# A change to a kernel

A Trainium2 kernel in Tile. Each change is traced through the code before it is run; then its result is given, and at the end why.

## The inputs

From the reference program:

~~~python
D_MODEL = 1024
BATCH = 1
SEQ = 1024
DEPTH = 1
DEC_BATCH = 8
DEC_SEQ = 4
PAST_LEN = 2048
PAGE_SIZE = 128
HEAD_DIM = 64
N_HEADS = D_MODEL // HEAD_DIM
N_CHUNK_HEADS = N_HEADS // 2
N_ATTN_HEADS = N_HEADS - N_CHUNK_HEADS
N_KV_HEADS = 2
Q_PER_KV = N_ATTN_HEADS // N_KV_HEADS
CHUNK_WIDTH = N_CHUNK_HEADS * HEAD_DIM
ATTN_WIDTH = N_ATTN_HEADS * HEAD_DIM
KV_WIDTH = N_KV_HEADS * HEAD_DIM
IN_WIDTH = 2 * CHUNK_WIDTH + ATTN_WIDTH + 2 * KV_WIDTH
SPLITS = (CHUNK_WIDTH, 2 * CHUNK_WIDTH, 2 * CHUNK_WIDTH + ATTN_WIDTH, 2 * CHUNK_WIDTH + ATTN_WIDTH + KV_WIDTH)
CHUNK = 128
WINDOW = 128
D_FF = 4 * D_MODEL
EPS = 1e-6
ATTN_SCALE = HEAD_DIM ** -0.5
kernel_name = 'hymba_chunkmlp_swa_sink_step'
_drawn_inputs = setup_inputs
def setup_inputs(seed: int = 0) -> dict:
    key = jax.random.key(seed)
    ks = jax.random.split(key, 20)
    f32 = jnp.float32
    win = min(WINDOW, PAST_LEN)
    nrm = lambda k, shape: jax.random.normal(k, shape, f32)
    return {
        'x_prompt': nrm(ks[0], (BATCH, SEQ, D_MODEL)),
        'x_sample': nrm(ks[1], (DEC_BATCH, DEC_SEQ, D_MODEL)),
        'cache_win_k': nrm(ks[2], (DEPTH, DEC_BATCH, win, N_KV_HEADS, HEAD_DIM)),
        'cache_win_v': nrm(ks[3], (DEPTH, DEC_BATCH, win, N_KV_HEADS, HEAD_DIM)),
        'w_in': nrm(ks[4], (DEPTH, D_MODEL, IN_WIDTH)) * D_MODEL ** -0.5,
        'g_pre_mix': 1.0 + 0.05 * nrm(ks[5], (DEPTH, D_MODEL)),
        'ln_v_g': 1.0 + 0.05 * nrm(ks[6], (DEPTH, CHUNK_WIDTH)),
        'ln_v_b': 0.02 * nrm(ks[7], (DEPTH, CHUNK_WIDTH)),
        'w_spatial': nrm(ks[8], (DEPTH, N_CHUNK_HEADS, CHUNK, CHUNK)) * 0.5 * CHUNK ** -0.5,
        'b_spatial': 1.0 + 0.1 * nrm(ks[9], (DEPTH, N_CHUNK_HEADS, CHUNK)),
        'attn_sinks': 0.5 * nrm(ks[10], (DEPTH, N_KV_HEADS, Q_PER_KV)),
        'g_out_chunk': 1.0 + 0.05 * nrm(ks[11], (DEPTH, CHUNK_WIDTH)),
        'g_out_attn': 1.0 + 0.05 * nrm(ks[12], (DEPTH, ATTN_WIDTH)),
        'w_o': nrm(ks[13], (DEPTH, CHUNK_WIDTH + ATTN_WIDTH, D_MODEL)) * (CHUNK_WIDTH + ATTN_WIDTH) ** -0.5,
        'g_post_mix': 1.0 + 0.05 * nrm(ks[14], (DEPTH, D_MODEL)),
        'g_pre_ffn': 1.0 + 0.05 * nrm(ks[15], (DEPTH, D_MODEL)),
        'w_up': nrm(ks[16], (DEPTH, D_MODEL, D_FF)) * D_MODEL ** -0.5,
        'w_down': nrm(ks[17], (DEPTH, D_FF, D_MODEL)) * D_FF ** -0.5,
        'g_post_ffn': 1.0 + 0.05 * nrm(ks[18], (DEPTH, D_MODEL)),
    }
def setup_inputs(seed=0):
    import zlib
    import numpy as np
    out = dict(_drawn_inputs(seed))
    spreads = {}
    factors = {'ln_v_b': 2.851}
    for name, (base, spread) in spreads.items():
        noise = np.random.default_rng([zlib.crc32(name.encode()), seed]).standard_normal(out[name].shape)
        drawn = base * np.exp(spread * noise) if base else spread * noise
        out[name] = __import__('jax').numpy.asarray(drawn.astype(out[name].dtype))
    for name, factor in factors.items():
        out[name] = (out[name] * factor).astype(out[name].dtype)
    return out
~~~

## The kernel

This version passes the check below. Parts that the changes do not touch are left out, as marked.

~~~python
from contextlib import ExitStack
import concourse.bass as bass
import concourse.tile as tile
from concourse import mybir
from concourse.masks import make_identity
from concourse._compat import with_exitstack
F32 = mybir.dt.float32
F32R = mybir.dt.float32r
BF16 = mybir.dt.bfloat16
AF = mybir.ActivationFunctionType
ALU = mybir.AluOpType
PSUM = bass.MemoryType.PSUM
DRAM = bass.MemoryType.DRAM
P = 128
D = 1024
KT = D // P
NCH = 8
S = NCH * P
NB = 8
L = 4
NS = NB * L
T = S + NS
HD = 64
NQ = 4
DFF = 4096
NFT = DFF // P
FB = 4
NFB = NFT // FB
EPS = 1e-6
GC = 0.7978845608028654
GA = 0.044715
TB = [(0, NS + 3 * P), (NS + 3 * P, 3 * P), (NS + 6 * P, 2 * P)]
TBT = [(NCH, 0, 1, 2), (3, 4, 5), (6, 7)]
GB = 4
@with_exitstack
def hymba_step(ctx: ExitStack, tc: tile.TileContext, a: dict):
    nc = tc.nc
    vec, act, pool, pe = nc.vector, nc.scalar, nc.gpsimd, nc.tensor
    def load(out, in_):
        tc.keep_in_program_order(nc.sync.dma_start(out=out, in_=in_))
    deferred = []
    def store(out, in_):
        deferred.append((out, in_))
    def flush():
        for out, in_ in deferred:
            tc.keep_in_program_order(nc.scalar.dma_start(out=out, in_=in_))
        deferred.clear()
    def mm(out, lhsT, rhs, start, stop):
        tc.keep_in_program_order(pe.matmul(out, lhsT, rhs, start=start, stop=stop))
    def transpose(out, in_, n):
        tc.keep_in_program_order(pe.transpose(out, in_, ident[:n, :n]))
    const = ctx.enter_context(tc.tile_pool(name="const", bufs=1))
    small = ctx.enter_context(tc.tile_pool(name="small", bufs=3))
    hpool = ctx.enter_context(tc.tile_pool(name="hpool", bufs=1))
    wpool = ctx.enter_context(tc.tile_pool(name="wpool", bufs=16))
    stage = ctx.enter_context(tc.tile_pool(name="stage", bufs=3))
    psum = ctx.enter_context(tc.tile_pool(name="psum", bufs=4, space=PSUM))
    dpool = ctx.enter_context(tc.tile_pool(name="dpool", bufs=1, space=DRAM))
    ident = const.tile([P, P], F32, name="ident")
    make_identity(nc, ident)
    neghalf = const.tile([P, GB], F32, name="neghalf")
    vec.memset(neghalf, -0.5)
    g_mix = const.tile([P, KT], F32, name="g_mix")
    g_out = const.tile([P, KT], F32, name="g_out")
    rstd1 = const.tile([P, NCH + 1], F32, name="rstd1")
    hT_hi = hpool.tile([P, KT, T], F32R, name="hT_hi")
    hT_lo = hpool.tile([P, KT, T], F32R, name="hT_lo")
    pcm = ExitStack()
    spool = pcm.enter_context(tc.tile_pool(name="spool", bufs=1))
    sT = spool.tile([P, KT, 2 * NS], F32R, name="sT")
    merged_d = dpool.tile([T, D], F32, name="merged_d")
    x2_d = dpool.tile([T, D], F32, name="x2_d")
    kv_d = dpool.tile([NS, 2 * P], F32, name="kv_d")
    order = [NCH] + list(range(NCH))
    def rows(t):
        return NS if t == NCH else P
    def cols(t):
        return slice(0, NS) if t == NCH else slice(NS + t * P, NS + (t + 1) * P)
    def prow(t):
# ... lines 80 to 89 stand in the diff
    def rms_scale(out, ssq, width, eps):
        ms = small.tile([P, GB], F32, name="ms")
        r, n = ssq.shape
        vec.tensor_scalar(ms[:r, :n], ssq, 1.0 / width, eps, ALU.mult, ALU.add)
        pool.tensor_tensor(out, ms[:r, :n], neghalf[:r, :n], ALU.pow)
    def rms_scale2(out, ms2):
        ms = small.tile([P, GB], F32, name="ms")
        r = ms2.shape[0]
        vec.scalar_tensor_tensor(ms[:r, 0:1], ms2[:, 0:1], EPS, ms2[:, 1:2], ALU.add, ALU.add)
        pool.tensor_tensor(out, ms[:r, 0:1], neghalf[:r, 0:1], ALU.pow)
    def raw_load(src, shape):
        raw = stage.tile([P, D], F32, name="raw")
        v = raw if len(shape) == 2 else raw.rearrange("p (a b) -> p a b", a=shape[1])
        v = v if len(shape) > 2 else v[:, :shape[1]]
        load(v, src)
        return v
    def unit():
        return wpool.tile([P, 2, 512], F32R, name="w")
    def zbank():
        return psum.tile([P, 512], F32, name="z")
    def tbank():
        return psum.tile([P, 512], F32, name="t")
    TERMS = ((0, 0), (0, 1), (1, 0))
    def gemm3(pss, lhs, rhs):
        n = len(lhs)
        for k in range(n):
            for i, (p, q) in enumerate(TERMS):
                for ps, rk in zip(pss, rhs[k]):
                    mm(ps, lhs[k][p], rk[q], k == 0 and i == 0, k == n - 1 and i == 2)
                yield
    def gemm2(pss, lhs, rhs):
        n = len(lhs)
        for k in range(n):
            for i in range(2):
                for ps, rk in zip(pss, rhs[k]):
                    mm(ps, lhs[k], rk[i], k == 0 and i == 0, k == n - 1 and i == 1)
                yield
    def gemm_x(t, pss, rhs):
        if t == NCH:
            return gemm2([ps[:2 * NS] for ps in pss], [sT[:, k] for k in range(KT)], rhs)
        c = cols(t)
        return gemm3(pss, [(hT_hi[:, k, c], hT_lo[:, k, c]) for k in range(KT)], rhs)
    def fold(t, ps):
        if t != NCH:
            return ps
        f = stage.tile([P, D], F32, name="raw")
        n = ps.shape[1]
        act.copy(f[:NS, 512:512 + n], ps[NS:2 * NS])
        vec.tensor_tensor(f[:NS, :n], ps[:NS], f[:NS, 512:512 + n], ALU.add)
        return f[:, :n]
    def run(g, n=None):
        if n is None:
            for _ in g:
                pass
        else:
            for _ in range(n):
                if next(g, g) is g:
                    return
    def chain(*gs):
        for g in gs:
            yield from g
    def hl(tile_, *idx):
# ... lines 152 to 164 stand in the diff
            load(xT[:, :, :r], a["xT_sample"] if t == NCH else a["xT_prompt"][t])
# ... lines 166 to 178 stand in the diff
            vec.tensor_scalar(rs8[:r], rs, -HD ** -0.5, None, ALU.mult)
            return rs, rs8
        wq, wkv = [], []
        def load_qkv():
            for k in range(KT):
                if k % 2 == 0:
                    raw = raw_load(a["w_qkv"][k * P:(k + 1) * P, :], [P, 768])
                else:
                    raw = sp.tile([P, NK], F32, name="sc", bufs=2)[:, 0:768]
                    load(raw, a["w_qkv"][k * P:(k + 1) * P, :])
                gain = g_mix[:, k:k + 1]
                w = unit()
                split(w[:, 0], w[:, 1], raw[:, 0:512], gain)
                wq.append(w)
                if k % 2 == 0:
                    w = unit()
                ws = slice((k % 2) * 256, (k % 2) * 256 + 256)
                w = w if k % 2 == 0 else wkv_t[-1]
                if k % 2 == 0:
                    wkv_t.append(w)
                split(w[:, 0, ws], w[:, 1, ws], raw[:, 512:768], gain)
                wkv.append((w[:, 0, ws], w[:, 1, ws]))
        wkv_t = []
        class Proj:
# ... lines 203 to 208 stand in the diff
                yield from gemm_x(self.t, [self.zq, self.zk], [[hl(wq[k]), wkv[k]] for k in range(KT)])
# ... lines 210 to 215 stand in the diff
                self.kvn = qp.tile([P, 256], F32, name="kvn")
# ... lines 217 to 222 stand in the diff
                    transpose(tq[:, j * r:(j + 1) * r], self.qn[:r, j, :], r)
                transpose(tk[:, 0:r], self.kvn[:r, 0:P], r)
                self.qT = qp.tile([P, 2, NQ * P], F32R, name="qT")
                split(self.qT[:, 0, 0:NQ * r], self.qT[:, 1, 0:NQ * r], tq[:, 0:NQ * r])
                if t < NCH:
                    split(kT_hi[:, prow(t)], kT_lo[:, prow(t)], tk[:, 0:P])
                else:
                    split(cT_hi[:, NB * P:NK], cT_lo[:, NB * P:NK], tk[:, 0:NS])
                v = self.kvn[:r, P:2 * P]
                if t < NCH:
                    self.v = qp.tile([P, 2, 2, HD], F32R, name="v", bufs=4)
                    split(self.v[:, :, 0], self.v[:, :, 1], v.rearrange("p (k d) -> p k d", k=2))
                    if t == NCH - 1:
# ... lines 236 to 242 stand in the diff
            junk = qp.tile([P, 512], BF16, name="junk", bufs=1)
            ssq = small.tile([P, 1], F32, name="ssqb")
            act.activation(junk[:r], on[:r], AF.Square, accum_out=ssq[:r])
            rb = small.tile([P, 1], F32, name="rb")
            rms_scale(rb[:r], ssq[:r], 512, EPS)
            vec.tensor_scalar(on[:r], on[:r], rb[:r], None, ALU.mult)
            store(merged_d[cols(t), 512:1024], on[:r])
        def inverse_sum(nsink, nm, lsum, n):
            e = small.tile([P, 8], F32, name="esink")
            vec.tensor_tensor(e[:, :n], nm, nsink, ALU.subtract)
            act.activation(e[:, :n], e[:, :n], AF.Exp)
            rz = small.tile([P, 8], F32, name="rz")
# ... lines 255 to 260 stand in the diff
            NK = NB * P + NS
            slope_s = sp.tile([P, 2], F32, name="slope_s")
            nsink_s = sp.tile([P, 2], F32, name="nsink_s")
            prepare(NCH)
            load_qkv()
            cur = Proj(NCH)
            prepare(0)
            cur.scales = stats(NCH)
            load(slope_s, a["slope_sample"])
            load(nsink_s, a["sink_sample"])
            load(nsink_b, a["sinks_b"])
            pool.tensor_scalar(nsink_s, nsink_s, -1.0, 0.0, ALU.mult, ALU.add)
            pool.tensor_scalar(nsink_b, nsink_b, -1.0, 0.0, ALU.mult, ALU.add)
# ... lines 274 to 283 stand in the diff
            kraw = raw_load(a["kT_cache"], [P, NB * P])
            split(cT_hi[:, 0:NB * P], cT_lo[:, 0:NB * P], kraw)
# ... lines 286 to 299 stand in the diff
            scs = [sp.tile([P, NK], F32, name="sc", bufs=2) for _ in range(2)]
            nms = [small.tile([P, 4], F32, name="m_s") for _ in range(2)]
            cuts = [(0, 512), (512, 512), (NB * P, NS)]
            for i, (c0, n) in enumerate(cuts):
                ps = [tbank() for _ in range(2)]
                gs = []
                for kv in range(2):
                    rr = slice(kv * HD, (kv + 1) * HD)
                    gs.append(gemm3([ps[kv][:, 0:n]], [(cur.qT[rr, 0, 0:qn], cur.qT[rr, 1, 0:qn])],
                                    [[(cT_hi[rr, c0:c0 + n], cT_lo[rr, c0:c0 + n])]]))
                for _ in TERMS:
                    for g in gs:
                        next(g)
                for kv in range(2):
                    vec.scalar_tensor_tensor(scs[kv][:, c0:c0 + n], dist_s[:, c0:c0 + n], slope_s[:, kv:kv + 1],
                                             ps[kv][:, 0:n], ALU.mult, ALU.add)
                    vec.tensor_reduce(nms[kv][:, i:i + 1], scs[kv][:, c0:c0 + n], mybir.AxisListType.X, ALU.min)
            run(bg, 26)
            lsums, rzs = [], []
            for kv in range(2):
                vec.tensor_copy(nms[kv][:, 3:4], nsink_s[:, kv:kv + 1])
                nm = small.tile([P, 1], F32, name="nm_s")
                vec.tensor_reduce(nm, nms[kv], mybir.AxisListType.X, ALU.min)
                lsum = small.tile([P, 1], F32, name="l_s")
                act.activation(scs[kv], scs[kv], AF.Exp, scale=-1.0, bias=nm, accum_out=lsum)
                rz = inverse_sum(nsink_s[:, kv:kv + 1], nm, lsum, 1)
                vec.tensor_scalar(scs[kv], scs[kv], rz[:, 0:1], None, ALU.mult)
            for kv in range(2):
                rr = slice(kv * HD, (kv + 1) * HD)
                pT = sp.tile([P, 2, (NB + 1) * P], F32R, name="pT")
                for b0 in range(0, NB + 1, 4):
                    nb = min(4, NB + 1 - b0)
                    kk = NS if b0 == NB else P
                    tp = tbank()
                    for b in range(b0, b0 + nb):
                        transpose(tp[:kk, (b - b0) * P:(b - b0 + 1) * P], scs[kv][:, b * P:b * P + kk], P)
                    bb = slice(b0 * P, (b0 + nb) * P)
                    split(pT[:kk, 0, bb], pT[:kk, 1, bb], tp[:kk, 0:nb * P])
# ... lines 338 to 354 stand in the diff
                    transpose(tp[:NS, j * P:(j + 1) * P], oT[:, j, :], P)
                on = qp.tile([P, 512], F32, name="on")
                vec.tensor_copy(on[:NS], tp[:NS])
                store_b(NCH, on)
            run(bg, 2)
            tail()
            tail = None
            flush()
# ... lines 363 to 401 stand in the diff
                nm = small.tile([P, 8], F32, name="m")
                lsum = small.tile([P, 8], F32, name="lsum")
                scs, lhs, rhs = [], [[], []], [[], []]
                for kv in range(2):
                    scs.append(cp.tile([P, NQ, 2 * P], F32, name="sc", bufs=3))
                for jj in range(2):
                    ps = [tbank().rearrange("p (j c) -> p j c", j=2) for _ in range(2)]
                    for j2 in range(2):
                        js = slice((2 * jj + j2) * P, (2 * jj + j2 + 1) * P)
                        gs = []
                        for kv in range(2):
                            rr = slice(kv * HD, (kv + 1) * HD)
                            gs.append(gemm3([ps[kv][:, j2, 0:nk]], [(cur.qT[rr, 0, js], cur.qT[rr, 1, js])],
                                            [[(kT_hi[rr, k0:k0 + nk], kT_lo[rr, k0:k0 + nk])]]))
                        for _ in TERMS:
                            for g in gs:
                                next(g)
                    for kv in range(2):
                        for j2 in range(2):
                            j = 2 * jj + j2
                            h = kv * NQ + j
                            vec.tensor_tensor_reduce(
                                scs[kv][:, j, 0:nk], ps[kv][:, j2, 0:nk], bias[:, h, 2 * P - nk:2 * P], 1.0,
# ... lines 425 to 434 stand in the diff
                        tp = tbank()
                        for j in range(NQ):
                            transpose(tp[:, j * P:(j + 1) * P], scs[kv][:, j, blk * P:(blk + 1) * P], P)
                        pT = cp.tile([P, 2, 512], F32R, name="pT", bufs=3)
                        split(pT[:, 0, :], pT[:, 1, :], tp)
# ... lines 440 to 462 stand in the diff
                        transpose(tp[:, j * P:(j + 1) * P], oT[:, j, :], P)
                    on = qp.tile([P, 512], F32, name="on")
                    vec.tensor_tensor(on.rearrange("p (j k d) -> p j k d", j=NQ, k=2),
                                      tp.rearrange("p (j k d) -> p j k d", j=NQ, k=2),
                                      rz.rearrange("p (k j) -> p j k", k=2).unsqueeze(3)
                                      .to_broadcast([P, NQ, 2, HD]), ALU.mult)
                    store_b(t, on)
                before = cur
            run(bg)
            tail()
# ... lines 473 to 480 stand in the diff
        load(ln_g, a["ln_g"].to_broadcast([P, 512]))
        load(ln_b, a["ln_b"].to_broadcast([P, 512]))
        bs = gp.tile([P, 8], F32, name="bs")
        bs_s = gp.tile([NS, 8], F32, name="bs_s")
        load(bs, a["bs"])
        load(bs_s, a["bs_sample"])
        load(g_out, a["g_out"])
        wsm = gp.tile([NS, 8, L], F32, name="wsm")
        load(wsm, a["wsT_sample"])
        wss = gp.tile([NS, 8, NB, L], F32, name="wss")
        pool.tensor_copy(wss, wsm.unsqueeze(2).to_broadcast([NS, 8, NB, L]))
        pool.affine_select(wss, wss, [[0, 8], [L, NB], [1, L]], ALU.is_ge, 0.0, base=0, channel_multiplier=-1)
        pool.affine_select(wss, wss, [[0, 8], [-L, NB], [0, L]], ALU.is_ge, 0.0, base=0, channel_multiplier=1)
        wss_hl = gp.tile([NS, 2, 8, NS], F32R, name="wss_hl")
        wsr = raw_load(a["wsT"], [P, 8, P])
        pool.affine_select(wsr, wsr, [[0, 8], [1, P]], ALU.is_ge, 0.0, base=0, channel_multiplier=-1)
        ws_hl = gp.tile([P, 2, 8, P], F32R, name="ws_hl")
        wo = []
        def load_wo(ks):
            for k in ks:
                raw = raw_load(a["w_o"][k * P:(k + 1) * P, :], [P, D])
                for h in range(2):
                    w = unit()
                    split(w[:, 0], w[:, 1], raw[:, h * 512:(h + 1) * 512], g_out[:, k:k + 1])
# ... lines 505 to 510 stand in the diff
        def transpose_split(hi, lo, src, r):
            for h in range(2):
                tp = tbank()
                for k in range(4):
                    transpose(tp[:, k * r:(k + 1) * r], src[:r, (4 * h + k) * P:(4 * h + k + 1) * P], r)
                split(hi[:, 4 * h:4 * h + 4, :], lo[:, 4 * h:4 * h + 4, :],
                      tp[:, 0:4 * r].rearrange("p (k c) -> p k c", k=4))
        def merge_transpose(t, mg):
            c = cols(t)
            if t == NCH:
# ... lines 521 to 533 stand in the diff
            ng, r = len(grp), rows(grp[0])
            s_hl, b_ = (wss_hl, bs_s) if ng == 1 else (ws_hl, bs)
            for g0 in range(0, 8, 2):
                ps = tbank().rearrange("p (g c d) -> p g c d", g=2, c=GB)
                for g in (g0, g0 + 1):
                    gs = slice(g * HD, (g + 1) * HD)
                    run(gemm3([ps[:r, g - g0, 0:ng, :]], [hl(s_hl, g)], [[hl(vb[:r], slice(0, ng), gs)]]))
                if bg is not None:
                    run(bg, 2)
                for g in (g0, g0 + 1):
                    gs = slice(g * HD, (g + 1) * HD)
                    vec.scalar_tensor_tensor(ub[:r, 0:ng, gs], ps[:r, g - g0, 0:ng, :], b_[:, g:g + 1],
                                             ub[:r, 0:ng, gs], ALU.add, ALU.mult)
            ssq = small.tile([P, GB], F32, name="ssqa")
            for i in range(ng):
                junk = up.tile([P, 512], BF16, name="junk", bufs=1)
                act.activation(junk[:r], ub[:r, i, :], AF.Square, accum_out=ssq[:r, i:i + 1])
            ra = small.tile([P, GB], F32, name="ra")
            rms_scale(ra[:r, :ng], ssq[:r, :ng], 512, 4.0 * EPS)
            for i in range(ng):
# ... lines 554 to 619 stand in the diff
        zo, g = proj_o(NCH)
        gate(*pending, g)
        flush()
        run(g)
    with ExitStack() as pcx:
        mp = pcx.enter_context(tc.tile_pool(name="mp", bufs=2))
        gcp = pcx.enter_context(tc.tile_pool(name="gcp", bufs=1))
        g_post = gcp.tile([P, D], F32, name="g_post")
        g_ffn = gcp.tile([P, D], F32, name="g_ffn")
        def pair(src):
            raw = raw_load(src, [P, D])
            ws = []
            for i in range(2):
                w = unit()
                split(w[:, 0], w[:, 1], raw[:, i * 512:(i + 1) * 512])
                ws.append(w.rearrange("p s (k c) -> p s k c", k=4))
            return ws
        def post(t, zo, xr):
            r = rows(t)
            c = cols(t)
            ssq2 = small.tile([P, 2], F32, name="ssqo")
            for h in range(2):
                junk = mp.tile([P, D], BF16, name="junk", bufs=1)
                act.activation(junk[:r, 0:512], zo[h][:r], AF.Square, scale=D ** -0.5, accum_out=ssq2[:r, h:h + 1])
            ro = small.tile([P, 1], F32, name="ro")
            rms_scale2(ro[:r], ssq2[:r])
            x2 = mp.tile([P, D], F32, name="x2")
            for h in range(2):
                hs = slice(h * 512, (h + 1) * 512)
                vec.scalar_tensor_tensor(x2[:r, hs], zo[h][:r], ro[:r], g_post[:r, hs], ALU.mult, ALU.mult)
            vec.tensor_tensor(x2[:r], x2[:r], xr[:r], ALU.add)
            store(x2_d[c, :], x2[:r])
            junk = mp.tile([P, D], BF16, name="junk", bufs=1)
            sx = small.tile([P, 1], F32, name="sx")
            act.activation(junk[:r], x2[:r], AF.Square, accum_out=sx[:r])
            r2 = small.tile([P, 1], F32, name="r2")
            rms_scale(r2[:r], sx[:r], D, EPS)
# ... lines 657 to 664 left out
        mg = mg1
        hns = []
        for i, t in enumerate(order):
# ... lines 668 to 670 left out
            if i > 0:
# ... lines 672 to 674 left out
                if i + 1 < len(order):
                    merge_transpose(order[i + 1], mg)
                    if i + 2 < len(order):
                        mg = merge_load(order[i + 2], mgp, "mg")
# ... lines 679 to 691 left out
    with ExitStack() as pf:
# ... lines 693 to 696 left out
        def up_part(f, ws, c0, n):
            ps = zbank()
# ... lines 699 to 704 left out
        def up_tiles(fts, ntb, first=None):
# ... lines 706 to 713 left out
        def down_one(b, fs, w, d, c0, n):
            ps = zbank()
# ... lines 716 to 721 left out
        class Finish:
# ... lines 723 to 725 left out
                self.x2 = stage.tile([P, D], F32, name="raw")
# ... lines 727 to 738 left out
            def scale(self):
# ... lines 740 to 755 left out
        for b in range(NFB):
            last = b + 1 == NFB
            nxt = [] if last else up_tiles([(b + 1) * FB], 3)
            ws = []
# ... lines 760 to 807 left out
def _layout(inp):
# ... lines 809 to 816 left out
    vc = inp["cache_win_v"][0].reshape(NB, P, P)
# ... lines 818 to 825 left out
    dist = P + q_ - k_
    ok = (dist >= 0) & (dist <= P)
    BIG = 1e30
    dist = np.where(ok, dist, BIG).astype(f32)
# ... lines 830 to 880 left out
    for i, (name, shape, _) in enumerate(_OUTS):
# ... lines 882 to 886 left out
~~~

## The check

Each version is built for the chip and then run in the instruction-level simulator with its race detector on. The run must end, and the outputs must be finite and agree with the reference within bounds. A version can fail by a data race, a semaphore race, a deadlock, NaN or inf, wrong values, a read of memory that it has not written, or a refusal by the build. The simulator fills memory that was never written with NaN and refuses most reads of bytes that still belong to an earlier tile. Tile gives a tile its slot at its first write; tiles of one tag take their slots in the order in which the code first writes them, while other ready work may be reordered; a deadlock over slots is found when the kernel is built. The race detector takes semaphore waits and drains, with what follows from them, as order. Queue order serves between TensorE's matmuls and transposes, except in the row-tile case below; on another engine it does not order a compute instruction's write after an earlier compute instruction's read, whatever the distance. It also counts as data races, when nothing orders them, two engines on one PSUM bank and 32-partition quadrant, reads included; two matmuls from different row tiles of one tiling mode into one bank and quadrant; and two Pool instructions in which different Q7 cores both read or both write the same 16 partitions, the cores being counted from each operand's start partition. A wait on an engine's compute instruction covers its earlier compute instructions. Most reads of SBUF or PSUM bytes last written under another tensor's name are refused, padding included.

## Change 1, to the kernel above

~~~diff
--- before.py
+++ after.py
@@ -80,10 +80,10 @@
         return slice(t * P, (t + 1) * P)
     def x_rows(t):
         return a["x_sample"] if t == NCH else a["x_prompt"][prow(t), :]
-    def split(hi, lo, src, scale=None):
+    def split(hi, lo, src, scale=None, pin=lambda i: i):
         if scale is None:
-            act.copy(hi, src)
-            vec.tensor_tensor(lo, src, hi.bitcast(F32), ALU.subtract)
+            pin(act.copy(hi, src))
+            pin(vec.tensor_tensor(lo, src, hi.bitcast(F32), ALU.subtract))
         else:
             act.activation(hi, src, AF.Copy, scale=scale)
             vec.scalar_tensor_tensor(lo, src, scale, hi.bitcast(F32), ALU.mult, ALU.subtract)
@@ -152,13 +152,14 @@
         return tile_[(slice(None), 0) + idx], tile_[(slice(None), 1) + idx]
     load(g_mix, a["g_mix"])
     with ExitStack() as pa:
+        kvp = pa.enter_context(tc.tile_pool(name="kvp", bufs=1))
         xp = pa.enter_context(tc.tile_pool(name="xp", bufs=2))
         qp = pa.enter_context(tc.tile_pool(name="qp", bufs=2))
-        kvp = pa.enter_context(tc.tile_pool(name="kvp", bufs=1))
         kT_hi = kvp.tile([P, S], F32R, name="kT_hi")
         kT_lo = kvp.tile([P, S], F32R, name="kT_lo")
         nsink_b = kvp.tile([P, 2, NQ], F32, name="nsink_b")
-        def prepare(t):
+        bias = kvp.tile([P, 8, 2 * P], F32, name="bias")
+        def prepare(t, pin=lambda i: i):
             r = rows(t)
             c = cols(t)
             xT = xp.tile([P, KT, P], F32, name="xT")
@@ -166,13 +167,13 @@
             if t == NCH:
                 split(sT[:, :, :NS], sT[:, :, NS:], xT[:, :, :r])
             else:
-                split(hT_hi[:, :, c], hT_lo[:, :, c], xT)
-        def stats(t):
+                split(hT_hi[:, :, c], hT_lo[:, :, c], xT, pin=pin)
+        def stats(t, pin=lambda i: i):
             r = rows(t)
             xn = stage.tile([P, D], F32, name="raw")
             load(xn[:r], x_rows(t))
             ssq = small.tile([P, 1], F32, name="ssq")
-            act.activation(xn[:r], xn[:r], AF.Square, accum_out=ssq[:r])
+            pin(act.activation(xn[:r], xn[:r], AF.Square, accum_out=ssq[:r]))
             rs = rstd1[:r, t:t + 1]
             rms_scale(rs, ssq[:r], D, EPS)
             rs8 = small.tile([P, 1], F32, name="rs8")
@@ -203,6 +204,7 @@
             def __init__(self, t):
                 self.t = t
                 self.r = rows(t)
+                self.evacuated = self.transposed = False
             def gemm(self):
                 self.zq = zbank()
                 self.zk = zbank()[:, 0:256]
@@ -210,6 +212,7 @@
             def evac(self):
                 r = self.r
                 rs, rs8 = self.scales
+                self.evacuated = True
                 zq, zk = fold(self.t, self.zq), fold(self.t, self.zk)
                 self.qn = qp.tile([P, NQ, P], F32, name="qn", bufs=1)
                 act.activation(self.qn[:r], zq[:r].rearrange("p (j c) -> p j c", j=NQ), AF.Copy, scale=rs8[:r])
@@ -217,6 +220,7 @@
                 vec.tensor_scalar(self.kvn[:r], zk[:r], rs, None, ALU.mult)
             def transposes(self):
                 r, t = self.r, self.t
+                self.transposed = True
                 tk = tbank()
                 tq = tbank()
                 for j in range(NQ):
@@ -236,7 +240,7 @@
                         store(a["win_k_prompt"], self.kvn[:, 0:P])
                         store(a["win_v_prompt"], self.kvn[:, P:2 * P])
                 else:
-                    split(vc[0:NS, NB, :, 0], vc[0:NS, NB, :, 1], v.rearrange("p (k d) -> p k d", k=2))
+                    split(vcs[2][0:NS, 0, :, 0], vcs[2][0:NS, 0, :, 1], v.rearrange("p (k d) -> p k d", k=2))
                     store(kv_d, self.kvn[0:NS])
         def store_b(t, on):
             r = rows(t)
@@ -255,6 +259,33 @@
             vec.tensor_tensor(rz[:, :n], e[:, :n], lsum, ALU.add)
             vec.reciprocal(rz[:, :n], rz[:, :n])
             return rz
+        def load_half(ws, name, k0=0, k1=KT):
+            for k in range(k0, k1, 2):
+                raw = raw_load(a[name][k * P:(k + 2) * P, :].rearrange("(k p) c -> p k c", k=2), [P, 2, 512])
+                for i in range(2):
+                    w = unit()
+                    split(w[:, 0], w[:, 1], raw[:, i], g_mix[:, k + i:k + i + 1])
+                    ws.append(w)
+        def proj_uv(t, ws):
+            z = zbank()
+            return z, gemm_x(t, [z], [[hl(w)] for w in ws])
+        projs = [Proj(t) for t in range(NCH)]
+        wv_, wu_, zvs = [], [], {}
+        def background():
+            for p in projs[1:]:
+                yield from p.gemm()
+                if p.t > 1 and not projs[p.t - 1].transposed:
+                    projs[p.t - 1].transposes()
+                p.evac()
+            for t in (NCH, 0, 1):
+                zvs[t], g = proj_uv(t, wv_)
+                yield from g
+        def reach(t):
+            while not projs[t].evacuated:
+                next(bg)
+            if not projs[t].transposed:
+                projs[t].transposes()
+        FILL = [[4,4,4,2,0]]+[[3,3,3,2,0]]*4+[[2,3,3,2,0]]+[[3,4,3,0,3]]+[[2,4,4,4,8]]
         tail = None
         with ExitStack() as ps_:
             sp = ps_.enter_context(tc.tile_pool(name="sp", bufs=1))
@@ -274,10 +305,11 @@
             run(cur.gemm())
             cT_hi = sp.tile([P, NK], F32R, name="cT_hi")
             cT_lo = sp.tile([P, NK], F32R, name="cT_lo")
-            vc = sp.tile([P, NB + 1, 2, 2, HD], F32R, name="vc")
+            vcs = [unit().rearrange("p a (b k h d) -> p (a b) k h d", b=2, k=2, h=2) for _ in range(2)]
+            vcs.append(sp.tile([P, 1, 2, 2, HD], F32R, name="vc"))
             dist_s = sp.tile([P, NK], F32, name="dist_s")
             cur.evac()
-            nxt = Proj(0)
+            nxt = projs[0]
             bg = nxt.gemm()
             run(bg, 4)
             cur.transposes()
@@ -286,14 +318,18 @@
             load(dist_s, a["dist_sample"])
             vraw = raw_load(a["v_cache"].rearrange("b c d -> c b d"), [P, NB, P])
             vraw = vraw.rearrange("p b (k d) -> p b k d", k=2)
-            split(vc[:, 0:NB, :, 0], vc[:, 0:NB, :, 1], vraw)
+            for i in range(2):
+                split(vcs[i][:, :, :, 0], vcs[i][:, :, :, 1], vraw[:, 4 * i:4 * i + 4])
             prepare(1)
             nxt.scales = stats(0)
+            dist = raw_load(a["dist_prompt"], [P, 2 * P])
+            for h in range(8):
+                pool.tensor_scalar(bias[:, h, :], dist, 2.0 ** -(h + 1), 0.0, ALU.mult, ALU.add)
             run(bg)
             nxt.evac()
-            nx2, proj2 = Proj(1), Proj(2)
-            bg = chain(nx2.gemm(), proj2.gemm())
+            projs[1].scales = stats(1)
             prepare(2)
+            bg = background()
             qn = NQ * NS
             oT = sp.tile([P, NQ, NS], F32, name="oT")
             kcnt = [P] * NB + [NS]
@@ -338,17 +374,17 @@
                 run(bg, 2)
                 po = tbank()
                 run(gemm2([po[:, 0:P]],
-                          [vc[:kcnt[b], b, kv].rearrange("p h d -> p (h d)") for b in range(NB + 1)],
+                          [vcs[b // 4][:kcnt[b], b % 4, kv].rearrange("p h d -> p (h d)") for b in range(NB + 1)],
                           [[hl(pT[:kcnt[b]], slice(b * P, (b + 1) * P))] for b in range(NB + 1)]))
                 ol = qp.tile([P, 512], BF16, name="junk", bufs=1).bitcast(F32)
                 act.copy(ol[0:HD, 0:P], po[HD:P, 0:P])
                 vec.tensor_tensor(oT[rr].rearrange("p j c -> p (j c)"), po[0:HD, 0:P], ol[0:HD, 0:P], ALU.add)
                 if kv == 0:
                     nxt.transposes()
-                    nx2.scales = stats(1)
-                    nx2.evac()
                 else:
-                    nx2.transposes()
+                    projs[2].scales = stats(2)
+                    prepare(3)
+                    reach(1)
             def tail(oT=oT):
                 tp = tbank()
                 for j in range(NQ):
@@ -363,39 +399,11 @@
             run(bg, 2)
         with ExitStack() as pc:
             cp = pc.enter_context(tc.tile_pool(name="cp", bufs=1))
-            bias = cp.tile([P, 8, 2 * P], F32, name="bias")
-            dist = raw_load(a["dist_prompt"], [P, 2 * P])
-            for h in range(8):
-                pool.tensor_scalar(bias[:, h, :], dist, 2.0 ** -(h + 1), 0.0, ALU.mult, ALU.add)
-            before, projs = None, {0: nxt, 1: nx2, 2: proj2}
-            def load_half(name):
-                ws = []
-                for k in range(0, KT, 2):
-                    raw = raw_load(a[name][k * P:(k + 2) * P, :].rearrange("(k p) c -> p k c", k=2), [P, 2, 512])
-                    for i in range(2):
-                        w = unit()
-                        split(w[:, 0], w[:, 1], raw[:, i], g_mix[:, k + i:k + i + 1])
-                        ws.append(w)
-                return ws
-            def proj_uv(t, ws):
-                z = zbank()
-                return z, gemm_x(t, [z], [[hl(w)] for w in ws])
+            before = None
             for t in range(NCH):
-                cur, nxt = projs[t], projs.get(t + 2)
-                if t + 2 < NCH:
-                    if t > 0:
-                        nxt = projs[t + 2] = Proj(t + 2)
-                        bg = nxt.gemm()
-                    nxt.scales = stats(t + 2)
-                    if t + 3 < NCH:
-                        prepare(t + 3)
-                elif t + 2 == NCH:
-                    wv_ = load_half("w_v")
-                    zv0, bg = proj_uv(NCH, wv_)
-                else:
-                    wu_ = load_half("w_u")
-                    zu0, bg = proj_uv(NCH, wu_)
+                cur = projs[t]
                 nblk = 1 if t == 0 else 2
+                F = FILL[min(t, len(FILL) - 1)]
                 k0 = (t + 1 - nblk) * P
                 nk = nblk * P
                 oT = cp.tile([P, NQ, P], F32, name="oT", bufs=1)
@@ -425,10 +433,22 @@
                                 nsink_b[:, kv, j:j + 1], ALU.add, ALU.min, nm[:, h:h + 1])
                             act.activation(scs[kv][:, j, 0:nk], scs[kv][:, j, 0:nk], AF.Exp, scale=-1.0,
                                            bias=nm[:, h:h + 1], accum_out=lsum[:, h:h + 1])
-                    run(bg, 2 if t == 0 else 2)
+                    run(bg, F[0])
+                if t + 3 < NCH:
+                    projs[t + 3].scales = stats(t + 3, tc.keep_in_program_order)
+                    if t + 4 < NCH:
+                        prepare(t + 4, tc.keep_in_program_order)
+                if t in (2, 4):
+                    load_half(wv_, "w_v", t - 2, t)
+                elif t == 5:
+                    load_half(wv_, "w_v", 4)
+                elif t == 6:
+                    load_half(wu_, "w_u", 0, 4)
+                elif t == 7:
+                    load_half(wu_, "w_u", 4)
                 if tail:
                     tail()
-                run(bg, 4 if t == 0 else 4)
+                run(bg, F[1])
                 for kv in range(2):
                     rr = slice(kv * HD, (kv + 1) * HD)
                     for blk in range(nblk):
@@ -440,23 +460,21 @@
                         v = (cur if blk == nblk - 1 else before).v
                         lhs[kv].append(v[:, kv].rearrange("p h d -> p (h d)"))
                         rhs[kv].append([hl(pT)])
-                        run(bg, 3 if t == 0 else 4)
+                        run(bg, F[2])
                 rz = inverse_sum(nsink_b.rearrange("p k j -> p (k j)"), nm, lsum, 8)
                 flush()
-                run(bg, 4 if nxt is None else None)
-                if nxt:
-                    nxt.evac()
+                run(bg, F[3])
                 for kv in range(2):
                     rr = slice(kv * HD, (kv + 1) * HD)
-                    po = zbank()
+                    po = tbank() if t in (6, 7) else zbank()
                     run(gemm2([po], lhs[kv], rhs[kv]))
                     ol = cp.tile([P, 512], F32, name="ol", bufs=2)
                     act.copy(ol[0:HD], po[HD:P])
                     vec.tensor_tensor(oT[rr].rearrange("p j c -> p (j c)"), po[0:HD], ol[0:HD], ALU.add)
-                    if kv == 0 and nxt:
-                        nxt.transposes()
-                    elif nxt is None:
-                        run(bg, 8)
+                    if kv == 0 and t + 2 < NCH:
+                        reach(t + 2)
+                    else:
+                        run(bg, F[4])
                 def tail(t=t, oT=oT, rz=rz):
                     tp = tbank()
                     for j in range(NQ):
@@ -473,8 +491,9 @@
             flush()
     with ExitStack() as pb:
         mgp = pcm.enter_context(tc.tile_pool(name="mgp", bufs=2))
+        zp = pb.enter_context(tc.tile_pool(name="zp", bufs=2))
+        gp = pb.enter_context(tc.tile_pool(name="gp", bufs=1))
         up = pb.enter_context(tc.tile_pool(name="up", bufs=2))
-        gp = pb.enter_context(tc.tile_pool(name="gp", bufs=1))
         ubp = pb.enter_context(tc.tile_pool(name="ubp", bufs=2))
         ln_g = gp.tile([P, 512], F32, name="ln_g")
         ln_b = gp.tile([P, 512], F32, name="ln_b")
@@ -505,6 +524,7 @@
                     wo.append(w)
         def merge_load(t, p, tag):
             r = rows(t)
+            flush()
             mg = p.tile([P, D], F32, name=tag)
             load(mg[:r], merged_d[cols(t), :])
             return mg
@@ -521,13 +541,16 @@
                 transpose_split(sT[:, :, :NS], sT[:, :, NS:], mg, NS)
             else:
                 transpose_split(hT_hi[:, :, c], hT_lo[:, :, c], mg, P)
-        def gelu2(out, ps, rs, r):
-            z = up.tile([P, 512], F32, name="z")
-            act.activation(z[:r], ps[:r], AF.Copy, scale=rs)
-            w = up.tile([P, 512], F32, name="gw")
-            act.activation(w[:r], ps[:r], AF.Square, scale=rs)
-            vec.tensor_scalar(w[:r], w[:r], GA, 1.0, ALU.mult, ALU.add)
-            vec.tensor_tensor(w[:r], w[:r], z[:r], ALU.mult)
+        rstd1g = gp.tile([P, NCH + 1], F32, name="rstd1g")
+        vec.tensor_scalar(rstd1g[:, 0:NCH], rstd1[:, 0:NCH], GA ** 0.5, None, ALU.mult)
+        vec.tensor_scalar(rstd1g[:NS, NCH:], rstd1[:NS, NCH:], GA ** 0.5, None, ALU.mult)
+        def gelu2(out, ps, t):
+            r = rows(t)
+            z = zp.tile([P, 512], F32, name="z")
+            act.activation(z[:r], ps[:r], AF.Copy, scale=rstd1[:r, t:t + 1])
+            w = zp.tile([P, 512], F32, name="gw")
+            act.activation(w[:r], ps[:r], AF.Square, scale=rstd1g[:r, t:t + 1])
+            vec.scalar_tensor_tensor(w[:r], w[:r], 1.0, z[:r], ALU.add, ALU.mult)
             act.activation(w[:r], w[:r], AF.Tanh, scale=GC)
             vec.scalar_tensor_tensor(out, w[:r], 1.0, z[:r], ALU.add, ALU.mult)
         def gate(grp, ub, vb, bg=None):
@@ -554,66 +577,74 @@
                 vec.tensor_scalar(ub[:r, i, :], ub[:r, i, :], ra[:r, i:i + 1], None, ALU.mult)
             rng = slice(cols(grp[0]).start, cols(grp[-1]).stop)
             store(merged_d[rng, 0:512].rearrange("(i p) c -> p i c", i=ng), ub[:r])
-        groups = [[NCH]] + [list(range(g0, g0 + GB)) for g0 in range(0, NCH, GB)]
-        pending = None
-        for gi, grp in enumerate(groups):
-            ng = len(grp)
-            ub = (up if ng == 1 else ubp).tile([P, ng, 512], F32, name="ub%d" % ng, bufs=1 if ng == 1 else 2)
-            vb = up.tile([P, 2, ng, 512], F32R, name="vb%d" % ng, bufs=1)
-            if gi == 2:
-                mg = merge_load(NCH, mgp, "mg")
-            for i, t in enumerate(grp):
-                r = rows(t)
-                if t == NCH:
-                    zv = fold(NCH, zv0)
-                else:
-                    zv, g = proj_uv(t, wv_)
-                    run(g)
-                flush()
-                if pending and gi == 2:
-                    gate(*pending)
-                    pending = None
-                vn = up.tile([P, 512], F32, name="vn")
-                gelu2(vn[:r], zv, rstd1[:r, t:t + 1], r)
-                st = small.tile([P, 6], F32, name="st")
-                vec.bn_stats(st[:r], vn[:r])
-                mv = small.tile([P, 2], F32, name="mv")
-                vec.bn_aggr(mv[:r], st[:r])
-                rv = small.tile([P, 1], F32, name="rv")
-                rms_scale(rv[:r], mv[:r, 1:2], 1.0, 4.0 * EPS)
-                vec.tensor_scalar(vn[:r], vn[:r], mv[:r, 0:1], rv[:r], ALU.subtract, ALU.mult)
-                vec.tensor_tensor(vn[:r], vn[:r], ln_g[:r], ALU.mult)
-                vec.tensor_tensor(vn[:r], vn[:r], ln_b[:r], ALU.add)
-                if t == NCH:
-                    store(a["chunk_v_sample"], vn[:r])
-                elif t == NCH - 1:
-                    store(a["chunk_v_prompt"], vn[:r])
-                split(vb[:r, 0, i, :], vb[:r, 1, i, :], vn[:r])
-            if gi == 0:
-                split(wss_hl[:, 0], wss_hl[:, 1], wss.rearrange("p g b l -> p g (b l)"))
-                split(ws_hl[:, 0], ws_hl[:, 1], wsr)
-            if gi == 2:
-                load_wo(range(0, 4))
-                mg0 = merge_load(0, mgp, "mg")
-            for i, t in enumerate(grp):
-                r = rows(t)
-                if t == NCH:
-                    zu = fold(NCH, zu0)
-                else:
-                    zu, g = proj_uv(t, wu_)
-                    run(g)
-                flush()
-                if pending:
-                    gate(*pending)
-                    pending = None
-                if t == NCH - 2:
-                    merge_transpose(NCH, mg)
-                    merge_transpose(0, mg0)
-                    mg1 = merge_load(1, mgp, "mg")
-                gelu2(ub[:r, i, :], zu, rstd1[:r, t:t + 1], r)
-                if t == NCH - 1:
-                    load_wo(range(4, KT))
-            pending = (grp, ub, vb)
+        def v_part(t, vb, i):
+            r = rows(t)
+            if t not in zvs:
+                zvs[t], g = proj_uv(t, wv_)
+                run(g)
+            flush()
+            yield
+            vn = up.tile([P, 512], F32, name="vn")
+            gelu2(vn[:r], fold(t, zvs[t]), t)
+            st = small.tile([P, 6], F32, name="st")
+            vec.bn_stats(st[:r], vn[:r])
+            mv = small.tile([P, 2], F32, name="mv")
+            vec.bn_aggr(mv[:r], st[:r])
+            rv = small.tile([P, 1], F32, name="rv")
+            rms_scale(rv[:r], mv[:r, 1:2], 1.0, 4.0 * EPS)
+            vec.scalar_tensor_tensor(vn[:r], vn[:r], mv[:r, 0:1], ln_g[:r], ALU.subtract, ALU.mult)
+            vec.scalar_tensor_tensor(vn[:r], vn[:r], rv[:r], ln_b[:r], ALU.mult, ALU.add)
+            if t == NCH:
+                store(a["chunk_v_sample"], vn[:r])
+            elif t == NCH - 1:
+                store(a["chunk_v_prompt"], vn[:r])
+            split(vb[:r, 0, i, :], vb[:r, 1, i, :], vn[:r])
+            yield
+        def u_part(t, ub, i):
+            r = rows(t)
+            zu, g = proj_uv(t, wu_)
+            run(g)
+            flush()
+            yield
+            gelu2(ub[:r, i, :], fold(t, zu), t)
+            yield
+        def part(p, between=None):
+            next(p)
+            if between:
+                between()
+            next(p)
+        def group_tiles(pool_, ng, bufs):
+            ub = pool_.tile([P, ng, 512], F32, name="ub%d" % ng, bufs=bufs)
+            return ub, up.tile([P, 2, ng, 512], F32R, name="vb%d" % ng, bufs=1)
+        def early_mt():
+            merge_transpose(NCH, mg)
+            merge_transpose(0, mg0)
+        first, second = list(range(GB)), list(range(GB, NCH))
+        ub_s, vb_s = group_tiles(up, 1, 1)
+        ub, vb = group_tiles(ubp, GB, 2)
+        part(v_part(NCH, vb_s, 0))
+        for i, t in enumerate(first):
+            part(v_part(t, vb, i))
+            if i == 2:
+                split(wss_hl[:, 0], wss_hl[:, 1], wss.rearrange("p g b l -> p g (b l)"),
+                      pin=tc.keep_in_program_order)
+                split(ws_hl[:, 0], ws_hl[:, 1], wsr, pin=tc.keep_in_program_order)
+        part(u_part(NCH, ub_s, 0))
+        for i, t in enumerate(first):
+            part(u_part(t, ub, i), (lambda: gate([NCH], ub_s, vb_s)) if i == 3 else None)
+        mg = merge_load(NCH, mgp, "mg")
+        pending = (first, ub, vb)
+        ub, vb = group_tiles(ubp, GB, 2)
+        for i, t in enumerate(second):
+            part(v_part(t, vb, i), (lambda: gate(*pending)) if i == 0 else None)
+        load_wo(range(0, 4))
+        mg0 = merge_load(0, mgp, "mg")
+        for i, t in enumerate(second):
+            part(u_part(t, ub, i), early_mt if t == NCH - 2 else None)
+            if t == NCH - 2:
+                mg1 = merge_load(1, mgp, "mg")
+        load_wo(range(4, KT))
+        pending = (second, ub, vb)
         def proj_o(t):
             zo = [zbank() for _ in range(2)]
             return zo, gemm_x(t, zo, [[hl(wo[2 * k]), hl(wo[2 * k + 1])] for k in range(KT)])
~~~

### Trace

1. Hunks in order.
   - `split` gains `pin`.
   - `kvp` opens before `xp`/`qp` and now holds `bias`.
   - `prepare` and `stats` take `pin`.
   - `Proj` gets `evacuated`/`transposed` flags.
   - `vc` becomes `vcs`: two `wpool` units plus a [P,1,2,2,64] tile.
   - `load_half` (now with a range of k) and `proj_uv` move up; `background`, `reach` and `FILL` are new.
   - The sample part loads `dist` earlier and uses `bg = background()`.
   - The prompt loop takes counts from `F`; `po` uses tag "t" at t=6,7.
   - `zp` opens first in `pb`; `merge_load` flushes; `gelu2` uses `rstd1g`; layer-norm is fused.
   - The group loop is unrolled into `v_part`/`u_part`.

2. Does SBUF grow? `vc` was 9·256·4 = 9216 bytes and is now 1024. `bias` adds 8·256·4 = 8192 while the sample pool is live, so the net change is 0. In the prompt loop `bias` only changes pool. In `pb`, `z` and `gw` move from `up` to `zp` with two buffers each, so the only growth is `rstd1g`, 36 bytes before padding. The printed tiles, padded, sum to about 220.9 KiB in `pb` against about 222.8 KiB in the sample part, which already fits.

3. `vcs` shapes: a unit [P,2,512] under `"p a (b k h d) -> p (a b) k h d"` gives [P,4,2,2,64]. `vraw[:, 4*i:4*i+4]` fills slots 0..3 of each. The reader uses `vcs[b // 4][:kcnt[b], b % 4, kv]`: b=0 gives vcs[0][0], b=7 gives vcs[1][3], b=8 gives vcs[2][:32, 0]. The last is written by `cur.transposes()` on rows 0:NS. All bytes read are written.

4. Pull count, with 24 yields per projection. The sample part pulls 26, 2, 2, 2, 2, reaching 34. t=0: 2·4+4+2·4+2=22, reaching 56. t=1..4 add 23 each: 79, 102, 125, 148. t=5 adds 21: 169. Projection p has its evac at pull 24p+1.
   - evac(1), pull 25: `projs[1].scales` is set just before `prepare(2)`.
   - evac(2), pull 49, falls in t=0; its scales come from the sample part's kv=1.
   - evac(4), pull 97, falls in t=2; its scales come from t=1. Its operands came from `prepare(4)` at t=0, before pull 73.
   - evac(7), pull 169, is the last of t=5's 21 pulls, in `run(bg, F[3])`, so `reach(7)` pulls nothing. Its scales come from t=4.
   
   Every `scales` and `hT` column precedes its reader.

5. Pull 169 also calls `proj_uv(NCH, wv_)`, which lists the weights at once. `wv_` holds 2 (t=2) + 2 (t=4) + 4 (t=5) = 8 units by then, so no k is short. zv(NCH) takes 169..184, zv(0) 185..208, zv(1) 209..232. t=6 adds 6+4+12+0+6=28, reaching 197; t=7 offers 44, which exhausts the generator. `run` returns on exhaustion.

6. `wpool` has 16 slots: 12 for qkv, 2 for `vcs`, 2 for wv at t=2. Units 17 and 18 at t=4 need the `vcs` slots, freed by the sample's value matmuls. The four at t=5 need qkv slots, last read by projection 7 at pulls 145..168; is that a cycle? Those matmuls stand in PE order ahead of pull 177, the first to need wv_[4], and the splits are unpinned. The eight wu units then use the remaining qkv slots, and 8+8=16. Their `raw` loads wait at most for those splits. No cycle.

7. `qn` has `bufs=1`, and evac(1) at pull 25 is now traced before `nxt.transposes()` reads projection 0's `qn`. Could that block? Projection 1's write waits for transposes(0). Between them PE issues pulls 25..28 (projection 2), the kv=0 transposes and the kv=0 value matmuls. Tag "z" then holds 2+2=4 banks, projection 0's already evacuated, so PE reaches transposes(0). evac(1) is not pinned, so other ACT work passes it. Closed by PE order and the four "z" slots.

8. `kvn` has two buffers: NCH, 0, 1. kvn(1) can take kvn(0)'s slot once transposes(0) is done; the `kv_d` store issued at the sample's `flush()` holds only kvn(NCH)'s. transposes(0) stands ahead of transposes(1) in PE order, so transposes(1) on PE and the tail behind it are released. Later, `v` needs t-1..t+2, which is 4 of 4; `qT(t+2)` comes after the scores of t, which is 2 of 2; at most two `rs8` are pending of three.

9. Suppose the pinned ACT work shares an order with `flush`. In iteration t it is the `stats(t+3)` activation, the `prepare(t+4)` copy, then the stores of tail(t-1). Those stores need PE transposes placed before them, and the next `prepare` feeds a gemm pulled only in a later stretch. Nothing earlier waits on a later pinned item.

10. PSUM "z": at t=5 there are zq7, zk7, zv(NCH), po(kv=0); both `po` tiles follow evac(7). At t=6,7 three banks stay held by `zvs`, and `po` moves to "t", where each earlier bank has a reader traced before it. The gemm2 for `po` is a full-height pair, with the same arguments. In `pb`, v(2) takes the fourth "z" bank. The Trainium skill asks that engines be kept apart by bank; each bank here is one tile with tracked dependencies.

11. `pb` arithmetic: Square with scale rs·√GA gives GA·z², then (w+1)·z, as before. `rstd1g[:NS, NCH:]` is written on 32 rows, those read. Layer-norm: (vn−mean)·g, then ·rv+b, the same product. The scalars are [P,1] operands and the tensors are SBUF, legal on VectorE.

12. Does `gate` have its operands? `wss_hl` and `ws_hl` are split after v(2); gate([NCH]) runs at u(3). Gate(first) runs between the halves of v(4), ahead of the second `vb4` write, so its single buffer frees. `merge_load` flushes those stores before its load of `merged_d`. `early_mt` overwrites sT and hT columns of tile 0 after u(NCH) and u(0) read them. mg1, third in a two-slot tag, follows the transposes of `mg`. `load_wo(0..3)` follows all v matmuls, and `load_wo(4..7)` all u matmuls. vn(NCH) is stored by the flush in v_part(0), before the third `vn`.

13. Weighing: every suspicion closed. The riskiest new access is evac(1) writing the single `qn` before transposes(0) is traced, closed by PE reaching `nxt.transposes()` without it; next is `load_half` at t=5, closed by projection 7's matmuls standing before pull 177. What remains is scheduler behaviour with tight slots. The forecast is a pass.

Verdict before the run: it passes the check (chance of passing: 84 in 100).

### Result

The version passed the check.

## Why change 1 passed

A near version produced NaN or inf:

~~~text
NonfiniteError: merged_d_91 has 16384 nan elements, 50%
~~~

From that version to this one:

~~~diff
--- before.py
+++ after.py
@@ -525,4 +525,5 @@
         def merge_load(t, p, tag):
             r = rows(t)
+            flush()
             mg = p.tile([P, D], F32, name=tag)
             load(mg[:r], merged_d[cols(t), :])
~~~

The easiest place to break was the sample tile's gate store. `gate` only queues it: `store(merged_d[rng, 0:512]...)` appends to `deferred`, and the DMA exists only once `flush()` is called. The old loop called that gate on the first trip of a later tile loop, so the `flush()` of the following trips issued it before `merge_load(NCH, mgp, "mg")`. The change runs `gate([NCH], ub_s, vb_s)` at `i == 3`, the last trip, after that trip's `flush()` inside `u_part`. The next statement is `mg = merge_load(NCH, mgp, "mg")`.

Without the added `flush()` in `merge_load`, the load is written ahead of the store, so no dependency can make it wait. It reads `merged_d[cols(t), :]` with columns 0:512 unwritten. That is 32 rows of 512, or 16384 elements, half of 32 × 1024: the message's "16384 nan elements, 50%". The other half came from `store_b`, flushed long before. With the line, the store precedes the load in code order and Tile orders the two on the DRAM tile. The deciding rule, that a deferred store is no write until `flush()`, comes from the code; the NaN fill comes from the check.

On a chip. No chip run of this version is shown, and a pass in the simulator leaves that open.

The trace in hindsight. The forecast was right. Step 12 decided it: "`merge_load` flushes those stores before its load of `merged_d`". That holds for gate([NCH]) only. Gate(first) runs in v(4), after `merge_load(NCH, ...)`, and the `flush()` in v_part(5) issues its store.

Step 10 is false in "At t=6,7 three banks stay held by `zvs`". At t=6 the pulls end at 197 and zv(1) starts at 209, so at most two are held there; three come at t=7.

The pull counts 56, 148, 169, 197 and 232 recount correctly. Step 13 ranked the `qn` write as riskiest, although the near version broke at the `merge_load` flush. The pass settles the open doubts on space and on slot deadlock for this build.

To carry over. When a change moves a producer whose store is deferred to the last trip of a loop, find the `flush()` between that producer and the next load of the same DRAM rows, since a load written first does not wait for it.
